# A change to a kernel

A Trainium2 kernel in raw Bass. Each change is traced through the code before it is run; then its result is given, and at the end why.

## The inputs

From the reference program:

~~~python
D_MODEL = 1024
BATCH = 1
SEQ = 128
DEPTH = 2
DEC_BATCH = 1
DEC_SEQ = 256
PAST_LEN = 128
GRID_W = 64
A_HEADS = 4
A_DH = 64
A_DV = 128
B_HEADS = 8
B_DH = 64
NA_ROWS = 8
NA_COLS = 16
C_HEADS = 4
C_DK = 64
C_DV = 128
RET_CHUNK = 128
N_BRANCH = 3
N_EXPERTS = 16
EXPERT_FF = 1024
EC_FACTOR = 2
ROPE_BASE = 10000.0
EPS = 1e-6
Q_BLOCK = 128
NEG_INF = -1e30
A_QK = A_HEADS * 2 * A_DH
A_V = A_HEADS * A_DV
B_W = B_HEADS * B_DH
C_QK = C_HEADS * C_DK
C_V = C_HEADS * C_DV
D_IN = 2 * A_QK + A_V + 3 * B_W + 2 * C_QK + 2 * C_V + N_BRANCH * D_MODEL
kernel_name = 'hybrid_diffusion_trunk_step'
~~~

The reference program's inputs, by name, type and shape:

~~~text
x_prompt: float32 [1, 128, 1024]
x_sample: float32 [1, 256, 1024]
cache_a_k: float32 [1, 2, 128, 4, 2, 64]
cache_a_v: float32 [1, 2, 128, 4, 128]
cache_b_k: float32 [1, 2, 128, 8, 64]
cache_b_v: float32 [1, 2, 128, 8, 64]
state_c_fwd: float32 [1, 2, 4, 64, 128]
state_c_bwd: float32 [1, 2, 4, 64, 128]
c: float32 [1, 1024]
c_ctx: float32 [1024]
w_mod: float32 [2, 1024, 6144]
b_mod: float32 [2, 6144]
norm_mix: float32 [2, 1024]
norm_ffn: float32 [2, 1024]
w_in: float32 [2, 1024, 7680]
diff_lambda: float32 [2, 4, 64]
diff_norm: float32 [2, 512]
na_rpb: float32 [2, 8, 15, 31]
ret_decay: float32 [2, 2, 4]
ret_norm: float32 [2, 512]
w_proj_a: float32 [2, 512, 1024]
w_proj_b: float32 [2, 512, 1024]
w_proj_c: float32 [2, 512, 1024]
w_out: float32 [2, 1024, 1024]
w_router: float32 [2, 1024, 16]
w_exp_gate: float32 [2, 16, 1024, 1024]
w_exp_up: float32 [2, 16, 1024, 1024]
w_exp_down: float32 [2, 16, 1024, 1024]
norm_final: float32 [1024]
~~~

## The kernel

This version passes the check below. Parts that the changes do not touch are left out, as marked.

~~~python
import math
from contextlib import ExitStack
import numpy as np
import concourse.bass as bass
from concourse import mybir
F32 = mybir.dt.float32
ALU = mybir.AluOpType
ACT = mybir.ActivationFunctionType
AX_X = mybir.AxisListType.X
P = 128
D = 1024
KD = D // P
NBLK = 3
T = NBLK * P
CTX = slice(0, P)
LAT = slice(P, T)
DEPTH = 2
GRID_W = 64
# ... lines 19 to 22 left out
NE = 16
CAP_CTX = 2 * P // NE
CAP_LAT = 2 * (T - P) // NE
HALF = P // 2
QUAD = 4
QUADS = NE // QUAD
SLOTS = 32
ROWS = CAP_LAT + CAP_CTX
EPS = 1e-6
SCALE = 64 ** -0.5
NEG = -1e30
SLAB = 512
RING = 4
EXPERT_SLABS = 6
EXPERT_BUFFERS = 9
# ... lines 38 to 43 stand in the diff
_at = 0
for _name, _width in (("ident", P), ("ones", P), ("eps", 1), ("one", 1), ("slot", SLOTS), ("gather_experts", NE),
                      ("cos", 2 * P), ("sin", 2 * P), ("below", P), ("above", P), ("is_below", P), ("is_above", P),
                      ("since", P), ("until", P), ("k_until", 1), ("k_since", 1), ("window", GRID_W)):
    CONST_AT[_name] = (_at, _at + _width)
# ... lines 49 to 52 left out
SPARE = 3
assert CONST_HEAD % 2 == 0 and CONST_COLS - CONST_HEAD + SCALARS >= 3 * SLAB
# ... lines 55 to 89 left out
    layer = np.zeros((DEPTH, 2), np.float32)
    for l in range(DEPTH):
        lam_init = 0.8 - 0.6 * math.exp(-0.3 * l)
        layer[l] = lam_init, 1.0 - lam_init
    return t, layer
def build(nc, x_in, cvec, cache_kT, cache_v, state_in_dram, w_mod, layer_vectors, layer_scalars,
          w_in, rpb_bias, w_pa, w_pb, w_pc, w_out, w_router, w_gate, w_up, w_down, norm_final, const_in,
          y_out, new_ak, new_av, new_bk, new_bv, new_sf, new_sb):
# ... lines 98 to 100 left out
    with ctx:
        ring = sb("ring", [P, RING, KD, SLAB])
        xT = sb("xT", [P, KD, T])
        hT = sb("hT", [P, KD, T])
# ... lines 105 to 112 left out
        final_gain = sb("final_gain", [P, KD])
        square_mem = sb("square", [P, T + SLAB])
        square = square_mem[:, 0:2 * T].rearrange("p (u t) -> p u t", u=2)
        rs = sb("rs", [P, T])
# ... lines 117 to 156 left out
        v_rows = dense[:, 24 * T:24 * T + 9 * SLAB].rearrange("p (m b e) -> p m b e", m=3, b=NBLK)
        assert 24 * T + 9 * SLAB <= DENSE
        vc_rows = merged.rearrange("p k t -> p (k t)")[:, 0:2 * SLAB]
        av_c = merged.rearrange("p k t -> p (k t)")[:, 0:SLAB]
        bv_c = merged.rearrange("p k t -> p (k t)")[:, SLAB:2 * SLAB]
        bias1 = merged.rearrange("p k t -> p (k t)")[:, 2 * SLAB:6 * SLAB].rearrange("p (h n) -> p h n", h=HEADS_B)
        bias = [bias0, bias1]
        ctx_state = bias0.rearrange("p h n -> p (h n)")[:, 0:SLAB].rearrange("p (d c e) -> p d c e", d=2, c=2)
# ... lines 165 to 174 left out
        x_rows = hT[:].rearrange("p k t -> p (k t)").rearrange("p (b d) -> p b d", b=NBLK)
# ... lines 176 to 187 left out
        xgT = dense[:, 4096:4096 + KD * QUAD * ROWS + 16]
        xgT_by_slot = xgT[:, 0:KD * QUAD * ROWS].rearrange("p (k s) -> p k s", s=ROWS)
        assert 4096 + KD * QUAD * ROWS + 16 == DENSE - 8192
        pick = tmp[:, 0, :].rearrange("p (b e s) -> p b e s", b=NBLK, e=QUAD)
        pick_g = tmp[:, 1, :].rearrange("p (b e s) -> p b e s", b=NBLK, e=QUAD)
        pick_gT = rs[:]
        act = flat(state0)
        hid = flat(state1)
        squared = [square[:, 0, :], square[:, 1, :], tmp[:, 1, :], act[:, 0:T]]
# ... lines 197 to 202 stand in the diff
        slot_of = routing[:, NBLK * NE:2 * NBLK * NE].rearrange("p (b e) -> p b e", b=NBLK)
        best = decay_t[:].rearrange("p a h -> p (a h)")[:, 0:16]
        left = square[:, 0, :]
        chosen = square[:, 1, :]
        place = tmp[:, 0, :]
        psum = ctx.enter_context(nc.psum_tensor("psum", [P, 8, SLAB], F32))
        Z = [0, 1]
        S = [2, 3]
        TR = [4, 7]
# ... lines 212 to 217 stand in the diff
            counts.append((s, per_layer))
            return s
        counts = []
        def from_layer(layer):
            def at(s, n):
                return layer * [k for other, k in counts if other is s][0] + n
            return at
        slab_in = [sem(f"slab_in{i}") for i in range(RING)]
        slab_rest = [sem(f"slab_rest{i}") for i in range(RING)]
# ... lines 227 to 233 stand in the diff
        head_in = sem("head_in")
        const_in_sb = sem("const_in_sb")
        vec_in = sem("vec_in")
        small_in = sem("small_in", 16)
        act_link = sem("act_link")
        dve_link = sem("dve_link")
        pool_link = sem("pool_link")
        c_ready = sem("c_ready")
# ... lines 242 to 247 stand in the diff
        values_in = sem("values_in", 16)
        state_in = sem("state_in", 16)
        bias_in = sem("bias_in", 32)
        stored = sem("stored", 32)
# ... lines 252 to 335 left out
        pick_ready = sem("pick_ready", QUADS)
        pick_g_ready = sem("pick_g_ready", QUADS)
        xg_full = sem("xg_full", 4 * QUADS)
        xg_act = sem("xg_act", 2 * QUADS)
        xg_dve = sem("xg_dve", 2 * QUADS)
        ht_full = sem("ht_full", NE)
        ht_read = sem("ht_read", NE)
        pgT_full = sem("pgT_full", QUADS)
        pgT_read = sem("pgT_read", QUADS)
# ... lines 345 to 348 left out
        down_full = sem("down_full", 2 * NE)
        down_act = sem("down_act", NE + 1)
        down_dve = sem("down_dve", NE + 1)
        sc_full = sem("sc_full", KD * QUADS)
        sc_read = sem("sc_read", KD * QUADS)
        V, A_, G, M = nc.vector, nc.scalar, nc.gpsimd, nc.tensor
# ... lines 355 to 374 left out
        EXPERT_ORDER = ([(0, s) for s in range(4)]
# ... lines 376 to 453 left out
        BUFFERS = [expert_buffers(l) for l in range(DEPTH)]
# ... lines 455 to 458 left out
        IN_PLACES = [x for i, x in enumerate(EXPERT_ORDER) if i != SPARE]
        OF_BUFFER = [len([i for i in range(len(IN_PLACES)) if i % EXPERT_BUFFERS == b]) for b in range(EXPERT_BUFFERS)]
        decay_cols = decays[:].rearrange("p c t -> p (c t)")
        SPARE_BLOCKS = ([kc_cols[:, n * SLAB:(n + 1) * SLAB] for n in range(2)] + [decay_cols[:, n * SLAB:(n + 1) * SLAB] for n in range(2)]
                        + [hid] + [const[:, CONST_HEAD + n * SLAB:CONST_HEAD + (n + 1) * SLAB] for n in range(3)])
        def expert_landed(l, i):
            return 16 * (l * OF_BUFFER[i % EXPERT_BUFFERS] + i // EXPERT_BUFFERS + 1)
        def last_in_buffer(b):
            return max(i for i in range(len(IN_PLACES)) if i % EXPERT_BUFFERS == b)
        LAST_DOWN = ((NE - 1, 4), (NE - 1, 5))
        assert EXPERT_ORDER[-2:] == list(LAST_DOWN)
        def whole_slab(x):
            return x.rearrange("p k n -> p (k n)").rearrange("p (k n) -> p k n", k=KD)
        def expert_used(l, i):
            e, s = IN_PLACES[i]
            signal = (gate_h, up_h, down_full)[s // 2]
            return signal, from_layer(l)(signal, 2 * e + s % 2 + 1)
# ... lines 476 to 495 left out
        with nc.Block() as block:
            @block.sync
            def _(sp):
                def load_half(layer, n, part):
                    to, of = slab_into(layer, n), slab_source(layer, n)
                    half = to.shape[1] // 2
                    rows = slice(half * part, half * (part + 1))
                    sp.dma_start(to[:, rows], of[:, rows]).then_inc((slab_in, slab_rest)[part][n % RING], 16)
# ... lines 504 to 508 left out
                sp.dma_start(xT[:], x_in).then_inc(x_loaded, 16)
# ... lines 510 to 517 left out
                for layer in range(DEPTH):
                    at = from_layer(layer)
                    def load_expert(i):
                        e, s = IN_PLACES[i]
                        w = (w_gate, w_up, w_down)[s // 2]
                        sp.dma_start(BUFFERS[layer][i % EXPERT_BUFFERS], w[layer, e, s % 2]).then_inc(expert_in[i % EXPERT_BUFFERS], 16)
                    def load_spare():
                        e, s = EXPERT_ORDER[SPARE]
                        cols = w_up[layer, e, s % 2].rearrange("p k n -> p (k n)")
                        sp.wait_ge(br_read, at(br_read, 3 * KD))
                        sp.wait_ge(c_done, at(c_done, HEADS_C))
                        sp.wait_ge(stored, at(stored, 32))
                        at_block = 0
                        for to in (kc_cols, decay_cols, hid, const[:, CONST_HEAD:CONST_HEAD + 3 * SLAB]):
# ... lines 532 to 543 stand in the diff
                            sp.wait_ge(c_done, at(c_done, HEADS_C))
                            sp.wait_ge(ko_st, at(ko_st, 32))
                            sp.wait_ge(v_stored, at(v_stored, 32))
                        elif i == 4:
                            sp.wait_ge(br_full, at(br_full, 3 * KD))
                        elif i == 8:
                            sp.wait_ge(w_full, at(w_full, KD))
                            sp.wait_ge(stored, at(stored, 32))
# ... lines 552 to 555 left out
                    for n in range(after_first if layer == 0 else 0, len(SLABS[layer])):
                        if n == (after_first + 1 if layer == 0 else RING):
                            if layer == 0:
                                sp.dma_start(const[:, CONST_HEAD:CONST_COLS], const_in[:, CONST_HEAD:]).then_inc(const_in_sb, 16)
                                sp.dma_start(final_gain[:], norm_final).then_inc(const_in_sb, 16)
                            else:
                                sp.wait_ge(chunk_ready, layer)
                                sp.wait_ge(sc_full, layer * KD * QUADS)
# ... lines 564 to 577 left out
                        else:
                            signal, count = expert_used(layer - 1, last_in_buffer(ring_position(layer - 1, n % RING)))
                            sp.wait_ge(signal, count)
                        load_slab(layer, n)
                    for c, (l, j) in enumerate(CHAIN[layer]):
                        buffer_free(CHAIN_AT[c])
                        sp.dma_start(whole_slab(BUFFERS[layer][CHAIN_AT[c]]), w_mod[l, j]).then_inc(chain_in[c], 16)
# ... lines 585 to 587 left out
                    e, s = IN_PLACES[SPLIT]
                    w = (w_gate, w_up, w_down)[s // 2][layer, e, s % 2]
                    sp.wait_ge(w_full, at(w_full, KD - 2))
                    sp.dma_start(BUFFERS[layer][SPLIT][:, 0:2], w[:, 0:2]).then_inc(split_in, 16)
                    buffer_free(SPLIT)
                    sp.dma_start(BUFFERS[layer][SPLIT][:, 2:4], w[:, 2:4]).then_inc(expert_in[SPLIT], 16)
                    for i in [8, 3, 4, 5] + list(range(EXPERT_BUFFERS, len(IN_PLACES))):
                        if i in CHAIN_AT[0:len(CHAIN[layer])]:
                            l, j = CHAIN[layer][CHAIN_AT.index(i)]
                            sp.wait_ge(z_full, f_of("mod", l, j) + 1)
                        elif i < EXPERT_BUFFERS:
                            buffer_free(i)
# ... lines 600 to 613 stand in the diff
            def _(pool):
                link = chain(pool, pool_link)
                def add_squares(layer, mixer):
                    at = from_layer(layer)
# ... lines 618 to 624 left out
                for layer in range(DEPTH):
# ... lines 626 to 629 left out
                    link(G.tensor_tensor(in_decay[:], in_decay[:], c_("is_below").unsqueeze(1).to_broadcast(four), ALU.mult))
                    link(G.tensor_tensor(bwd_decay[:], bwd_decay[:], c_("is_above").unsqueeze(1).to_broadcast(four), ALU.mult))
                    G.tensor_tensor(in_decay[:], in_decay[:], bwd_decay[:], ALU.add).then_inc(in_decay_ready, 1)
                    pool.wait_ge(bias_in, at(bias_in, 32))
                    for b in bias:
                        rows = b.rearrange("p h (r c) -> p (h r) c", c=GRID_W)
                        G.tensor_tensor(rows, rows, c_("window").unsqueeze(1).to_broadcast([P, 32, GRID_W]), ALU.add).then_inc(bias_ready, 1)
# ... lines 637 to 640 left out
                    G.memset(xgT[:, KD * QUAD * ROWS:KD * QUAD * ROWS + 16], 0.0).then_inc(rows_zero, 1)
                    add_squares(layer, 1)
                    pool.wait_ge(up_h, at(up_h, 2))
                    for rows in out_ctx:
                        G.memset(rows, 0.0).then_inc(ctx_zero, 1)
                    add_squares(layer + 1, 0)
            @block.tensor
            def _(pe):
                def norm_part(bank, mixer, k, of_layer=None):
# ... lines 650 to 652 left out
                    M.matmul(psum[:, bank, 0:T], ones, squared[k % 4], start=k == added and k < KD - 1, stop=k == KD - 1).then_inc(sq_summed, 1)
                def norm_added(bank, mixer, of_layer=None):
# ... lines 655 to 657 left out
                    M.matmul(psum[:, bank, 0:T], ones, sum_sq, start=added == KD - 1, stop=False)
                def norm_sum(bank, mixer, of_layer=None):
                    l = layer if of_layer is None else of_layer
                    for k in range(ADDED[l, mixer], KD - 1):
                        norm_part(bank, mixer, k, of_layer)
                    norm_added(bank, mixer, of_layer)
                    norm_part(bank, mixer, KD - 1, of_layer)
                pe.wait_ge(c_ready, 1)
                pe.wait_ge(head_in, 16)
                for layer in range(DEPTH):
# ... lines 668 to 682 left out
                    def mod_slab(l, j):
# ... lines 684 to 692 left out
                        bank = bank_free(f)
# ... lines 694 to 714 left out
                    def z_group(l, g):
# ... lines 716 to 720 left out
                        bank = bank_free(f)
# ... lines 722 to 733 left out
                    def a_norm(l, t):
                        f = f_of("norm", l, t)
                        pe.wait_ge(a_sq, at(a_sq, t + 1))
                        M.matmul(psum[:, bank_free(f), 0:T], ones, square[:, t % 2, :], start=True, stop=True).then_inc(z_full, 1)
# ... lines 738 to 883 left out
                    def c_mean(h):
# ... lines 885 to 889 left out
                        M.matmul(psum[:, TR[0], 0:T], ones, c_raw[:, h % 2, :], start=True, stop=True).then_inc(cmean_full, 1)
                    def c_var(h):
# ... lines 892 to 894 left out
                        M.matmul(psum[:, TR[1], 0:T], ones, square[:, h % 2, :], start=True, stop=True).then_inc(cvar_full, 1)
# ... lines 896 to 928 left out
                    for j in range(KD):
# ... lines 930 to 943 left out
                        if j == 1:
# ... lines 945 to 947 left out
                            for k in range(KD):
                                q = k % 4
                                last = M.matmul(psum[32 * q:32 * q + 32, O[0], 0:2], w_r[:, k, :], modT_all[:, layer, 24 + k, :], start=k < 4, stop=k >= 4)
# ... lines 951 to 955 left out
                    norm_added(TR[0], 1)
                    pe.wait_ge(shift_ready, at(shift_ready, 3))
                    M.matmul(psum[:, O[1], 0:NBLK * NE], ones, router_shift.rearrange("p g e -> p (g e)"), start=True, stop=False)
                    router_part(range(4, KD - 1))
                    norm_part(TR[0], 1, KD - 1)
                    router_part(range(KD - 1, KD)).then_inc(lgT_full, 1)
                    def x_transposed(n):
                        b, half = divmod(n, 2)
                        for q in range(4):
                            last = transpose(psum[:, X_BANKS[n], q * P:(q + 1) * P], xT[:, 4 * half + q, b * P:(b + 1) * P])
# ... lines 966 to 968 left out
                    for b in range(NBLK):
                        last = M.matmul(psum[:, O[1], b * NE:(b + 1) * NE], tmp[:, 1, b * P:(b + 1) * P], c_("gather_experts"), start=False, stop=b == NBLK - 1)
                    last.then_inc(lg_full, 1)
                    pe.wait_ge(rs_ready, at(rs_ready, 2))
                    for b in range(NBLK):
                        last = M.matmul(psum[:, TR[0], 2 * b:2 * b + 2], rs[:, b * P:(b + 1) * P], ident[:, 0:2], start=True, stop=True)
# ... lines 975 to 978 left out
                    for b in range(NBLK):
                        last = transpose(psum[0:NE, TR[1], b * P:(b + 1) * P], aff[:, b, :])
# ... lines 981 to 989 left out
                    for b in range(NBLK):
                        last = transpose(psum[:, TR[0], b * NE:(b + 1) * NE], place[0:NE, b * P:(b + 1) * P])
# ... lines 992 to 996 left out
                    def gather(quad):
# ... lines 998 to 1002 left out
                        if quad >= 2:
                            pe.wait_ge(sc_read, at(sc_read, KD * (quad - 1)))
                        for half in range(2):
                            chunks = range(4 * half, 4 * half + 4)
                            for k in chunks:
                                for b in (1, 2):
                                    last = M.matmul(psum[:, XG[half], (k % 4) * P:(k % 4 + 1) * P], x_rows[:, b, k * P:(k + 1) * P],
                                                    pick[:, b].rearrange("p e s -> p (e s)"), start=b == 1, stop=b == 2)
                            last.then_inc(xg_full, 1)
                            for k in chunks:
# ... lines 1013 to 1020 stand in the diff
                            else:
                                i = IN_PLACES.index((expert, s))
                                w = BUFFERS[layer][i % EXPERT_BUFFERS]
                                pe.wait_ge(expert_in[i % EXPERT_BUFFERS], expert_landed(layer, i))
                                if i == SPLIT:
                                    pe.wait_ge(split_in, at(split_in, 16))
                            if expert % QUAD == 0 and s < 2:
                                pe.wait_ge(xg_act, at(xg_act, 2 * (expert // QUAD) + s + 1))
                                pe.wait_ge(xg_dve, at(xg_dve, 2 * (expert // QUAD) + s + 1))
                            for kk in range(KD // 2):
                                k = (s % 2) * (KD // 2) + kk
                                for half in range(2):
                                    last = M.matmul(psum[HALF * half:HALF * (half + 1), bank, :], lhsT(k),
                                                    SPARE_BLOCKS[2 * kk + half] if spare else w[:, kk, half * SLAB:(half + 1) * SLAB], start=k == 0, stop=k == KD - 1)
                            last.then_inc(signal, 1)
                    def gathered_chunk(expert):
                        def chunk(k):
                            at = (k * QUAD + expert % QUAD) * ROWS
                            return xgT[:, at:at + HALF]
                        return chunk
                    def gate_product(expert):
                        if expert >= 1:
                            pe.wait_ge(silu_ready, at(silu_ready, expert))
                        product(expert, 0, S[0], gate_h, gathered_chunk(expert))
                    def up_product(expert):
                        if expert >= 1:
                            pe.wait_ge(hid_ready, at(hid_ready, expert))
                        else:
                            pe.wait_ge(z_read, ALL_FILLERS[layer])
                        product(expert, 2, S[1], up_h, gathered_chunk(expert))
                    def hidden_transposed(expert):
                        pe.wait_ge(hid_ready, at(hid_ready, expert + 1))
                        if expert >= 1:
                            pe.wait_ge(ht_read, at(ht_read, expert))
                        for q in range(4):
                            last = transpose(psum[:, TR[0], q * P:(q + 1) * P], hid[:, q * P:(q + 1) * P])
                        last.then_inc(ht_full, 1)
                    def down_product(expert):
                        pe.wait_ge(ht_read, at(ht_read, expert + 1))
# ... lines 1060 to 1079 stand in the diff
                        pe.wait_ge(pick_g_ready, at(pick_g_ready, quad + 1))
                        if quad >= 1:
                            pe.wait_ge(sc_read, at(sc_read, KD * quad))
                        for b in range(NBLK):
                            last = transpose(psum[:, SC[3], b * P:(b + 1) * P], pick_g[:, b].rearrange("p e s -> p (e s)"))
                        last.then_inc(pgT_full, 1)
                    def scatter(quad):
                        pe.wait_ge(down_act, at(down_act, QUAD * (quad + 1)))
                        pe.wait_ge(down_dve, at(down_dve, QUAD * (quad + 1)))
                        pe.wait_ge(pgT_read, at(pgT_read, quad + 1))
                        if quad + 1 < QUADS:
                            pe.wait_ge(xg_act, at(xg_act, 2 * (quad + 2)))
                            pe.wait_ge(xg_dve, at(xg_dve, 2 * (quad + 2)))
                        for n in range(KD):
                            if quad == QUADS - 1 and n == 4:
                                pe.wait_ge(down_act, at(down_act, NE + 1))
                                pe.wait_ge(down_dve, at(down_dve, NE + 1))
                            if n >= 4:
                                pe.wait_ge(sc_read, at(sc_read, KD * quad + n - 3))
                            cols = slice((n % 4) * P, (n % 4 + 1) * P)
                            M.matmul(psum[:, SC[n % 4], CTX], out_ctx[n // 4][:, cols], pick_gT[:, CTX], start=True, stop=True)
                            M.matmul(psum[:, SC[n % 4], LAT], out_lat[n // 4][:, cols], pick_gT[:, LAT], start=True, stop=True).then_inc(sc_full, 1)
                    gather(0)
                    gate_product(0)
                    up_product(0)
                    for e in range(NE):
# ... lines 1106 to 1112 stand in the diff
                            picks_transposed(quad)
                        if e + 1 < NE:
                            up_product(e + 1)
                        if nth == 2 and quad + 1 < QUADS:
# ... lines 1117 to 1120 left out
                    scatter(QUADS - 1)
                norm_sum(TR[0], 0, DEPTH)
            @block.scalar
            def _(sc):
                link = chain(sc, act_link)
                def squares(layer, mixer):
                    at = from_layer(layer)
                    first = mixer * KD
                    for k in range(KD):
                        if mixer:
                            sc.wait_ge(w_read, at(w_read, k + 1))
                        elif layer:
                            sc.wait_ge(sc_read, at(sc_read, 0) - KD + k + 1)
# ... lines 1134 to 1137 left out
                        A_.activation(squared[k % 4], xT[:, k, :], ACT.Square).then_inc(sq_ready, 1)
# ... lines 1139 to 1144 left out
                for layer in range(DEPTH):
                    at = from_layer(layer)
                    modT, scale_mix, scale_ffn = modT_all[:, layer], scale_mix_all[:, layer], scale_ffn_all[:, layer]
                    def inverse_rms(bank, n):
                        sc.wait_ge(sq_summed, summed_by(layer, n - 1) + KD - ADDED[layer, n - 1])
                        link(A_.activation(rs[:], psum[:, bank, 0:T], ACT.Ln, scale=1.0 / D, bias=c_("eps")))
                        A_.activation(rs[:], rs[:], ACT.Exp, scale=-0.5).then_inc(rs_ready, 1)
                    def modulate(first, last):
                        for k in range(first, last):
                            if k not in DVE_MODULATES:
                                sc.wait_ge(norm_mul, at(norm_mul, k + 1))
                                for g, cols in enumerate((CTX, LAT)):
                                    last = A_.activation(hT[:, k, cols], hT[:, k, cols], ACT.Identity,
                                                         bias=modT[:, k, g:g + 1], scale=scale_mix[:, k, g:g + 1])
                                last.then_inc(h_act, 1)
                    def read_mod(l, j):
# ... lines 1161 to 1166 left out
                        A_.activation(mod_rows(l, j), psum[:, filler_bank(f), :], ACT.Copy).then_inc(z_read, 1)
                    def read_modT(l, j):
                        f = f_of("modT", l, j)
                        sc.wait_ge(z_full, f + 1)
                        A_.activation(mod_parts(j).rearrange("p (c q g) -> p c q g", c=4, q=4),
                                      psum[:, filler_bank(f), :].rearrange("p (c q w) -> p c q w", c=4, q=4)[:, :, :, 0:2],
                                      ACT.Copy).then_inc(z_read, 1)
                    def read_z(l, g):
# ... lines 1175 to 1177 left out
                        if kind == "rows":
                            mixer = {2: 0, 5: 1, 7: 2}[slab]
                            A_.activation(v_rows[:, mixer, j, :], psum[:, filler_bank(f), :], ACT.Copy).then_inc(z_read, 1)
                        else:
                            chunk = {0: AQ, 1: AK, 3: BQ, 4: BK, 6: CQ, 8: CG}[slab] + j
                            s = SCALE if chunk in (CK, CK + 1) else 1.0
                            A_.activation(zT[:, chunk, :], psum[:, filler_bank(f), 0:T], ACT.Copy, scale=s).then_inc(z_read, 1)
                    def read_norm(l, t):
# ... lines 1186 to 1189 left out
                        A_.activation(tmp[:, t % 2, :], psum[:, Z[f % 2], 0:T], ACT.Ln, scale=1.0 / P, bias=c_("eps")).then_inc(z_read, 1)
                        sc.wait_ge(z_read, f + 1)
                        A_.activation(tmp[:, t % 2, :], tmp[:, t % 2, :], ACT.Exp, scale=-0.5).then_inc(nrs, 1)
# ... lines 1193 to 1259 left out
                    def read_pT(n):
# ... lines 1261 to 1264 left out
                        A_.activation(probsT[:, n % 2, 0, 0:keys], psum[:, TR[0], 0:keys], ACT.Copy).then_inc(pT_act, 1)
                    def read_o(n):
                        mixer, u = divmod(n, UNITS)
                        if u % NBLK == NBLK - 1:
                            c = u // NBLK
                            sc.wait_ge(o_full, at(o_full, n + 1))
                            A_.activation(zT[:, (AQ, BQ)[mixer] + c, :], psum[:, O[c % 2], 0:T], ACT.Copy).then_inc(o_read, 1)
# ... lines 1272 to 1298 left out
                    A_.activation(cg_sig, zT[:, CG:CG + 4, :].rearrange("p c t -> p (c t)"), ACT.Exp, scale=-1.0).then_inc(cg_exp, 1)
                    sc.wait_ge(st_full, at(st_full, 1))
                    A_.activation(ctx_state.rearrange("p d c e -> p (d c e)"), psum[:, TR[0], :], ACT.Copy).then_inc(st_ev, 1)
                    sc.wait_ge(st_ev, at(st_ev, 1))
                    for d, out in enumerate((new_sf, new_sb)):
                        sc.dma_start(out[layer].rearrange("(c i) k e -> (i k) c e", c=2), ctx_state[:, d]).then_inc(stored, 16)
                    for m in range(3 * KD):
# ... lines 1306 to 1309 left out
                        if 3 <= m <= HEADS_C + 2:
# ... lines 1311 to 1314 left out
                            A_.activation(c_rs[:, h % 2, :], psum[:, TR[1], 0:T], ACT.Ln, scale=1.0 / P, bias=c_("eps")).then_inc(crs, 1)
                            sc.wait_ge(crs, at(crs, h + 1))
                            A_.activation(c_rs[:, h % 2, :], c_rs[:, h % 2, :], ACT.Exp, scale=-0.5).then_inc(crs_read, 1)
                        if 1 <= m <= HEADS_C:
# ... lines 1319 to 1322 left out
                            A_.activation(c_raw[:, h % 2, :], psum[:, O[h % 2], 0:T], ACT.Copy).then_inc(co_read, 1)
# ... lines 1324 to 1326 left out
                        A_.activation(gate_e[m % 2], psum[:, Z[1], 0:T], ACT.Exp, scale=-1.0).then_inc(gate_exp, 1)
                    squares(layer, 1)
                    inverse_rms(TR[0], 2)
# ... lines 1330 to 1333 left out
                    A_.activation(rs_columns, psum[:, TR[0], 0:6], ACT.Copy).then_inc(rs_col_read, 1)
                    def read_x(n):
# ... lines 1336 to 1338 left out
                        A_.activation(x_rows[:, b, (n % 2) * 512:(n % 2 + 1) * 512], psum[:, X_BANKS[n], :], ACT.Copy,
                                      scale=rs_columns[:, 2 * b:2 * b + 1]).then_inc(hr_ev, 1)
# ... lines 1341 to 1343 left out
                    sc.wait_ge(stored, at(stored, 32))
                    A_.preload_act_table(ACT.Silu)
                    read(CHAIN_FILL[layer][EARLY_CHAIN[layer]:])
                    def read_gathered(quad):
                        for part in range(2):
                            sc.wait_ge(xg_full, at(xg_full, 4 * quad + 2 * part + 1))
                            for q in range(4):
                                k = 4 * part + q
                                last = A_.activation(xgT_by_slot[:, QUAD * k:QUAD * (k + 1), 0:CAP_LAT],
                                                     psum[:, XG[part], q * P:(q + 1) * P].rearrange("p (e s) -> p e s", s=CAP_LAT), ACT.Identity,
                                                     bias=modT[:, 24 + k, 1:2], scale=scale_ffn[:, k, 1:2])
                            last.then_inc(xg_act, 1)
                    def silu(expert):
                        sc.wait_ge(gate_h, at(gate_h, 2 * expert + 2))
                        if expert >= 1:
                            sc.wait_ge(hid_ready, at(hid_ready, expert))
                        A_.activation(act, psum[:, S[0], :], ACT.Silu).then_inc(silu_ready, 1)
                    read_gathered(0)
                    silu(0)
                    for e in range(NE):
                        quad, nth = divmod(e, QUAD)
                        if e + 1 < NE:
                            silu(e + 1)
# ... lines 1367 to 1374 stand in the diff
                            break
                        sc.wait_ge(down_full, at(down_full, 2 * e + 2))
                        for half in range(2):
                            last = A_.activation(out_lat[half][SLOTS * nth:SLOTS * (nth + 1)], psum[HALF * half:HALF * half + CAP_LAT, TR[1], :], ACT.Copy)
                        last.then_inc(down_act, 1)
                    for part in range(2):
                        sc.wait_ge(down_full, at(down_full, 2 * NE - 1 + part))
# ... lines 1382 to 1390 stand in the diff
            @block.vector
            def _(dve):
                then = chain(dve, dve_link)
                steps = [0, 0]
                def finish_mods(l, first, last):
# ... lines 1396 to 1401 left out
                    then(V.tensor_tensor(modT_all[:, l, cols, :], modT_all[:, l, cols, :],
                                         vecT_all[:, l, cols].unsqueeze(2).to_broadcast([P, n, 2]), ALU.add))
# ... lines 1404 to 1408 left out
                def finish_scale(l, out, rows, gain, chunks=slice(0, KD)):
                    n = chunks.stop - chunks.start
                    return V.scalar_tensor_tensor(out=out[:, l, chunks], in0=modT_all[:, l, rows, :], scalar=1.0,
                                                  in1=vecT_all[:, l, gain].unsqueeze(2).to_broadcast([P, n, 2]), op0=ALU.add, op1=ALU.mult)
                dve.wait_ge(head_in, 16)
                dve.wait_ge(x_loaded, 16)
                for layer in range(DEPTH):
                    at = from_layer(layer)
                    modT, scale_mix, scale_ffn, vecT = modT_all[:, layer], scale_mix_all[:, layer], scale_ffn_all[:, layer], vecT_all[:, layer]
                    def normed():
                        dve.wait_ge(rs_ready, at(rs_ready, 1))
                        def modulated(chunks):
                            for k in chunks:
                                dve.wait_ge(norm_mul, at(norm_mul, k + 1))
                                for g, cols in enumerate((CTX, LAT)):
                                    last = V.tensor_scalar(hT[:, k, cols], hT[:, k, cols], scale_mix[:, k, g:g + 1], modT[:, k, g:g + 1],
                                                           ALU.mult, ALU.add)
                                last.then_inc(h_dve, 1)
                        for k in range(KD):
                            V.tensor_tensor(hT[:, k, :], xT[:, k, :], rs[:], ALU.mult).then_inc(norm_mul, 1)
# ... lines 1429 to 1439 left out
                    def decays():
# ... lines 1441 to 1443 left out
                        prod = rs[:, 0:P].rearrange("p (a d) -> p a d", a=2)
# ... lines 1445 to 1504 left out
                    for t in range(A_STEPS):
# ... lines 1506 to 1508 left out
                        if 1 <= t <= UNITS:
# ... lines 1510 to 1513 left out
                            V.tensor_copy(probsT[:, n % 2, 1, 0:keys], psum[:, TR[1], 0:keys]).then_inc(pT_dve, 1)
# ... lines 1515 to 1522 left out
                    for kind, (b, d) in enumerate(((0, 0), (0, 1), (1, 0), (2, 1))):
                        rows = psum[:, S[b // 2], (b % 2) * 2 * P:(b % 2 + 1) * 2 * P].rearrange("p (h e) -> p h e", h=4)
                        V.tensor_tensor(k_dec[:, kind, :].rearrange("p (h e) -> p h e", h=4), rows,
                                        k_decay[:, d, :].unsqueeze(2).to_broadcast(heads), ALU.mult).then_inc(kr_ev, 1)
                    for d in range(2):
                        for c in range(2):
                            V.tensor_tensor(q_dec[:, d, c, :].rearrange("p (b t) -> p b t", b=2),
                                            zT[:, CQ + c, LAT].rearrange("p (b t) -> p b t", b=2),
                                            q_decay[:, d, c, :].unsqueeze(1).to_broadcast([P, 2, P]), ALU.mult).then_inc(qd_ready, 1)
# ... lines 1532 to 1542 left out
                    for m in range(3 * KD):
                        branch, j = divmod(m, KD)
                        if m < HEADS_C:
# ... lines 1546 to 1549 left out
                            V.tensor_tensor(att[:, m % 2, :].rearrange("p (b t) -> p b t", b=NBLK),
                                            psum[:, S[m % 2], 0:T].rearrange("p (b t) -> p b t", b=NBLK),
                                            in_decay[:, m, :].unsqueeze(1).to_broadcast(blocks), ALU.mult).then_inc(att_ready, 1)
# ... lines 1553 to 1579 left out
                    for g in range(2):
                        V.tensor_tensor(router_scaled[:, g], w_r[:], scale_ffn[:, :, g].unsqueeze(2).to_broadcast([P, KD, 32]), ALU.mult).then_inc(router_ready, 1)
# ... lines 1582 to 1598 left out
                    V.tensor_tensor(tmp[:, 1, CTX], psum[:, O[0], CTX], rs[:, CTX], ALU.mult).then_inc(lgT_read, 1)
                    V.tensor_tensor(tmp[:, 1, LAT], psum[:, TR[1], LAT], rs[:, LAT], ALU.mult).then_inc(lgT_read, 1)
# ... lines 1601 to 1605 left out
                    V.tensor_tensor(aff, logits, per_block[:, 0:3].unsqueeze(2).to_broadcast(wide), ALU.subtract).then_inc(lg_max, 1)
# ... lines 1607 to 1609 left out
                    V.tensor_tensor(aff, aff, per_block[:, 8:11].unsqueeze(2).to_broadcast(wide), ALU.mult).then_inc(aff_ready, 1)
                    dve.wait_ge(affT_full, at(affT_full, 1))
                    rows = slice(0, NE)
# ... lines 1613 to 1635 left out
                    for part, (cols, cap) in enumerate(parts):
                        wait_for(part)
                        V.tensor_tensor(place[rows, cols], place[rows, cols], chosen[rows, cols], ALU.mult).then_inc(slots_ready, 1)
                    dve.wait_ge(slots_tr, at(slots_tr, 1))
                    V.tensor_copy(slot_of, psum[:, TR[0], 0:NBLK * NE].rearrange("p (b e) -> p b e", b=NBLK)).then_inc(slots_ev, 1)
                    dve.wait_ge(slots_ev, at(slots_ev, 1))
                    dve.wait_ge(rows_zero, at(rows_zero, 1))
                    def choose(quad):
# ... lines 1644 to 1648 left out
                        V.tensor_tensor(pick, c_("slot").unsqueeze(1).unsqueeze(1).to_broadcast(shape),
                                        slot_of[:, :, experts].unsqueeze(3).to_broadcast(shape), ALU.is_equal).then_inc(pick_ready, 1)
                        dve.wait_ge(pick_ready, at(pick_ready, quad + 1))
                        V.tensor_tensor(pick_g, pick, aff[:, :, experts].unsqueeze(3).to_broadcast(shape), ALU.mult).then_inc(pick_g_ready, 1)
                    def read_gathered(quad):
                        for part in range(2):
                            dve.wait_ge(xg_full, at(xg_full, 4 * quad + 2 * part + 2))
                            for q in range(4):
                                k = 4 * part + q
                                last = V.tensor_scalar(xgT_by_slot[:, QUAD * k:QUAD * (k + 1), CAP_LAT:ROWS],
                                                       psum[:, XG[2 + part], q * HALF:(q + 1) * HALF].rearrange("p (e s) -> p e s", s=CAP_CTX),
                                                       scale_ffn[:, k, 0:1], modT[:, 24 + k, 0:1], ALU.mult, ALU.add)
                            last.then_inc(xg_dve, 1)
                    def gated(expert):
                        dve.wait_ge(silu_ready, at(silu_ready, expert + 1))
                        dve.wait_ge(up_h, at(up_h, 2 * expert + 2))
                        if expert >= 1:
                            dve.wait_ge(ht_full, at(ht_full, expert))
                        V.tensor_tensor(hid, act, psum[:, S[1], :], ALU.mult).then_inc(hid_ready, 1)
                    def residual(quad):
                        for n in range(KD):
                            dve.wait_ge(sc_full, at(sc_full, KD * quad + n + 1))
                            for g, cols in enumerate((CTX, LAT)):
                                last = V.scalar_tensor_tensor(out=xT[:, n, cols], in0=psum[:, SC[n % 4], cols], scalar=modT[:, 40 + n, g:g + 1],
                                                              in1=xT[:, n, cols], op0=ALU.mult, op1=ALU.add)
                            last.then_inc(sc_read, 1)
# ... lines 1675 to 1677 left out
                    for e in range(NE):
# ... lines 1679 to 1686 left out
                        if nth == 1:
                            dve.wait_ge(pgT_full, at(pgT_full, quad + 1))
                            V.tensor_copy(pick_gT, psum[:, SC[3], 0:T]).then_inc(pgT_read, 1)
                            if quad + 1 < QUADS:
# ... lines 1691 to 1693 left out
                        if nth == 2 and quad + 1 < QUADS:
# ... lines 1695 to 1697 left out
                        dve.wait_ge(down_full, at(down_full, 2 * e + 2))
                        if e == 0:
                            dve.wait_ge(ctx_zero, at(ctx_zero, 2))
                        for half in range(2):
                            last = V.tensor_copy(out_ctx[half][SLOTS * nth:SLOTS * nth + CAP_CTX], psum[HALF * half + CAP_LAT:HALF * half + ROWS, TR[1], :])
                        last.then_inc(down_dve, 1)
                    for part in range(2):
                        dve.wait_ge(down_full, at(down_full, 2 * NE - 1 + part))
# ... lines 1706 to 1718 stand in the diff
         ("new_c_bwd", (1, DEPTH, HEADS_C, 64, 128))]
def kernel(**inputs):
    import numpy as _np
    import concourse.bacc as _bacc
# ... lines 1723 to 1736 left out
    w_in_cols[:, :, 0:2 * SLAB] = w_in_cols[:, :, 0:2 * SLAB].reshape(DEPTH, D, 16, 64)[..., ROPE_ORDER].reshape(DEPTH, D, 2 * SLAB)
# ... lines 1738 to 1744 left out
    def slabs(w, n):
        d, rows, cols = w.shape
        return w.reshape(d, rows // P, P, n, cols // n).transpose(0, 3, 2, 1, 4)
    def expert_slabs(w):
        return w.reshape(DEPTH, NE, 2, KD // 2, P, D).transpose(0, 1, 2, 4, 3, 5)
    def down_slabs(w):
        rows = _np.array(expert_slabs(w))
        columns = w[:, NE - 1].reshape(DEPTH, KD, P, 2, SLAB).transpose(0, 3, 2, 1, 4)
        rows[:, NE - 1] = columns.reshape(DEPTH, 2, P, KD // 2, D)
        return rows
    def out_slabs(w):
        columns = w.reshape(DEPTH, KD, P, 2, 2, SLAB // 2).transpose(0, 3, 2, 4, 1, 5)
        return columns.reshape(DEPTH, 2, P, KD, SLAB)
    feeds = [
# ... lines 1759 to 1771 left out
        ("w_up", expert_slabs(a["w_exp_up"])), ("w_down", down_slabs(a["w_exp_down"])),
# ... lines 1773 to 1796 left out
~~~

## The check

Each version is built for the chip and then run in the instruction-level simulator with its race detector on. The run must end, and the outputs must be finite and agree with the reference within bounds. A version can fail by a data race, a semaphore race, a deadlock, NaN or inf, wrong values, a read of memory that it has not written, or a refusal by the build. The simulator fills memory that was never written with NaN and refuses most reads of bytes that still belong to an earlier tile.

## Change 1, to the kernel above

~~~diff
--- before.py
+++ after.py
@@ -38,6 +38,7 @@
 CHAIN_MODS = 3
 ADDED = {(0, 0): 4, (0, 1): 7, (1, 0): 4, (1, 1): 7, (2, 0): 4}
 BEGUN = (4, 2)
+GAIN_BY_ACT = (6, 7)
 DVE_MODULATES = (3, 6, 7)
 DENSE = 3 * KD * SLAB + 1552
 CONST_AT = {}
@@ -197,6 +198,7 @@
         router_scaled = flat(hT)[:, 0:2 * KD * 32].rearrange("p (g k e) -> p g k e", g=2, k=KD)
         router_shift = w_r[:].rearrange("p k e -> p (k e)")[:, 0:NBLK * NE].rearrange("p (g e) -> p g e", g=NBLK)
         hidT = square_mem[:, T:T + SLAB].rearrange("p (q h s) -> p q h s", q=4, h=2)
+        last_hidT = act.rearrange("p (q h s) -> p q h s", q=4, h=2)
         out_lat = [kc_cols[:, half * SLAB:(half + 1) * SLAB] for half in range(2)]
         out_ctx = [flat(q_decay), flat(in_decay)]
         aff = routing[:, 0:NBLK * NE].rearrange("p (b e) -> p b e", b=NBLK)
@@ -212,6 +214,7 @@
         O = [5, 6]
         X_BANKS = S + Z + O
         XG = [Z[0], Z[1], O[0], O[1]]
+        LAST_BANKS = [S[1], TR[0]]
         SC = [Z[0], Z[1], O[0], O[1]]
         def sem(name, per_layer=0):
             s = ctx.enter_context(nc.semaphore(name))
@@ -227,7 +230,7 @@
         spare_in = sem("spare_in", 64)
         split_in = sem("split_in", 16)
         expert_in = [sem(f"expert_in{i}") for i in range(EXPERT_BUFFERS)]
-        last_rest = sem("last_rest", 16)
+        last_rest = [sem(f"last_rest{i}", 16) for i in range(2)]
         chain_in = [sem(f"chain_in{i}") for i in range(CHAIN_MODS)]
         rows_in = sem("rows_in")
         x_loaded = sem("x_loaded")
@@ -242,6 +245,8 @@
         z_full = sem("z_full")
         z_read = sem("z_read")
         y_ready = sem("y_ready")
+        y_act = sem("y_act")
+        y_dve = sem("y_dve")
         top_link = [sem("top_link_ctx"), sem("top_link_lat")]
         router_in = sem("router_in", 16)
         keys_in = sem("keys_in", 16)
@@ -532,12 +537,12 @@
                             width = to.shape[1]
                             sp.dma_start(to, cols[:, at_block:at_block + width]).then_inc(spare_in, 16)
                             at_block += width
-                    def load_last():
+                    def load_last(i):
+                        part = i - (len(IN_PLACES) - 2)
                         for half in range(2):
-                            i = len(IN_PLACES) - 1
                             rows = slice(half * KD // 2, (half + 1) * KD // 2)
-                            signal = (expert_in[i % EXPERT_BUFFERS], last_rest)[half]
-                            sp.dma_start(whole_slab(BUFFERS[layer][i % EXPERT_BUFFERS])[:, rows], whole_slab(w_down[layer, NE - 1, 1])[:, rows]).then_inc(signal, 16)
+                            signal = (expert_in[i % EXPERT_BUFFERS], last_rest[part])[half]
+                            sp.dma_start(whole_slab(BUFFERS[layer][i % EXPERT_BUFFERS])[:, rows], whole_slab(w_down[layer, NE - 1, part])[:, rows]).then_inc(signal, 16)
                     EARLY = 3
                     def buffer_free(i):
                         if i < EARLY:
@@ -600,14 +605,14 @@
                         else:
                             signal, count = expert_used(layer, i - EXPERT_BUFFERS)
                             sp.wait_ge(signal, count)
-                        if i == len(IN_PLACES) - 1:
-                            load_last()
+                        if i >= len(IN_PLACES) - 2:
+                            load_last(i)
                         else:
                             load_expert(i)
-                for k in range(KD):
-                    sp.wait_ge(y_ready, k + 1)
-                    sp.dma_start(y_out[:, k, :], xT[:, k, :]).then_inc(stored, 16)
-                sp.wait_ge(stored, 32 * DEPTH + 16 * KD)
+                for n in range(KD // 2):
+                    sp.wait_ge(y_ready, n + 1)
+                    sp.dma_start(y_out[:, 2 * n:2 * n + 2, :], hT[:, 2 * n:2 * n + 2, :]).then_inc(stored, 16)
+                sp.wait_ge(stored, 32 * DEPTH + 8 * KD)
                 sp.wait_ge(v_stored, 32 * DEPTH)
                 sp.wait_ge(ko_st, 32 * DEPTH)
             @block.gpsimd
@@ -1013,8 +1018,10 @@
                                 last = M.matmul(psum[:, XG[2 + half], (k % 4) * HALF:(k % 4 + 1) * HALF], x_rows[:, 0, k * P:(k + 1) * P],
                                                 pick[:, 0, :, 0:CAP_CTX], start=True, stop=True)
                             last.then_inc(xg_full, 1)
-                    def product(expert, s0, bank, signal, lhsT):
+                    def product(expert, s0, bank, signal, lhsT, between=None):
                         for s in (s0, s0 + 1):
+                            if between and s > s0:
+                                between()
                             spare = EXPERT_ORDER[SPARE] == (expert, s)
                             if spare:
                                 pe.wait_ge(spare_in, at(spare_in, 64))
@@ -1060,20 +1067,19 @@
                         if expert >= 1:
                             pe.wait_ge(down_act, at(down_act, expert))
                             pe.wait_ge(down_dve, at(down_dve, expert))
-                        product(expert, 4, TR[1], down_full, lambda k: hidT[:, k % 4, k // 4, :])
+                        product(expert, 4, TR[1], down_full, lambda k: hidT[:, k % 4, k // 4, :],
+                                (lambda: hidden_transposed(NE - 1)) if expert == NE - 2 else None)
                     def last_down_product():
                         pe.wait_ge(ht_read, at(ht_read, NE))
-                        pe.wait_ge(down_act, at(down_act, NE - 1))
-                        pe.wait_ge(down_dve, at(down_dve, NE - 1))
                         for part in range(2):
                             i = IN_PLACES.index(LAST_DOWN[part])
                             w = whole_slab(BUFFERS[layer][i % EXPERT_BUFFERS])
                             pe.wait_ge(expert_in[i % EXPERT_BUFFERS], expert_landed(layer, i))
                             for k in range(KD):
-                                if part and k == KD // 2:
-                                    pe.wait_ge(last_rest, at(last_rest, 16))
+                                if k == KD // 2:
+                                    pe.wait_ge(last_rest[part], at(last_rest[part], 16))
                                 for side in range(2):
-                                    last = M.matmul(psum[HALF * side:HALF * (side + 1), TR[1 - part], 0:SLAB // 2], hidT[:, k % 4, k // 4, :],
+                                    last = M.matmul(psum[HALF * side:HALF * (side + 1), LAST_BANKS[part], 0:SLAB // 2], last_hidT[:, k % 4, k // 4, :],
                                                     w[:, k, side * SLAB // 2:(side + 1) * SLAB // 2], start=k == 0, stop=k == KD - 1)
                             last.then_inc(down_full, 1)
                     def picks_transposed(quad):
@@ -1106,7 +1112,8 @@
                         quad, nth = divmod(e, QUAD)
                         if e + 1 < NE:
                             gate_product(e + 1)
-                        hidden_transposed(e)
+                        if e + 1 < NE:
+                            hidden_transposed(e)
                         if nth == 0 and quad:
                             scatter(quad - 1)
                         if nth == 1:
@@ -1367,8 +1374,12 @@
                         if e + 2 == NE:
                             sc.wait_ge(silu_ready, at(silu_ready, NE))
                             A_.preload_act_table_set("natural_log_exp_and_others")
-                        sc.wait_ge(ht_full, at(ht_full, e + 1))
-                        A_.activation(hidT.rearrange("p q h s -> p (q h s)"), psum[:, TR[0], :], ACT.Copy).then_inc(ht_read, 1)
+                        if e + 1 < NE:
+                            sc.wait_ge(ht_full, at(ht_full, e + 1))
+                            A_.activation(hidT.rearrange("p q h s -> p (q h s)"), psum[:, TR[0], :], ACT.Copy).then_inc(ht_read, 1)
+                        if e + 2 == NE:
+                            sc.wait_ge(ht_full, at(ht_full, NE))
+                            A_.activation(act, psum[:, TR[0], :], ACT.Copy).then_inc(ht_read, 1)
                         if nth == 2 and quad + 1 < QUADS:
                             read_gathered(quad + 1)
                         if e + 1 == NE:
@@ -1382,9 +1393,11 @@
                         for side in range(2):
                             cols = slice(side * SLAB // 2, (side + 1) * SLAB // 2)
                             last = A_.activation(out_lat[part][SLOTS * (QUAD - 1):SLOTS * QUAD, cols],
-                                                 psum[HALF * side:HALF * side + CAP_LAT, TR[1 - part], 0:SLAB // 2], ACT.Copy)
+                                                 psum[HALF * side:HALF * side + CAP_LAT, LAST_BANKS[part], 0:SLAB // 2], ACT.Copy)
                         last.then_inc(down_act, 1)
                     squares(layer + 1, 0)
+                for k in GAIN_BY_ACT:
+                    A_.activation(hT[:, k, :], xT[:, k, :], ACT.Copy, scale=final_gain[:, k:k + 1]).then_inc(y_act, 1)
                 sc.wait_ge(sq_summed, summed_by(DEPTH, 1))
                 link(A_.activation(rs[:], psum[:, TR[0], 0:T], ACT.Ln, scale=1.0 / D, bias=c_("eps")))
                 A_.activation(rs[:], rs[:], ACT.Exp, scale=-0.5).then_inc(rs_ready, 1)
@@ -1706,13 +1719,18 @@
                         for side in range(2):
                             cols = slice(side * SLAB // 2, (side + 1) * SLAB // 2)
                             last = V.tensor_copy(out_ctx[part][SLOTS * (QUAD - 1):SLOTS * (QUAD - 1) + CAP_CTX, cols],
-                                                 psum[HALF * side + CAP_LAT:HALF * side + ROWS, TR[1 - part], 0:SLAB // 2])
+                                                 psum[HALF * side + CAP_LAT:HALF * side + ROWS, LAST_BANKS[part], 0:SLAB // 2])
                         last.then_inc(down_dve, 1)
                     residual(QUADS - 1)
+                for k in range(KD - len(GAIN_BY_ACT)):
+                    V.tensor_scalar(hT[:, k, :], xT[:, k, :], final_gain[:, k:k + 1], None, ALU.mult).then_inc(y_dve, 1)
                 dve.wait_ge(rs_ready, 2 * DEPTH + 1)
-                for k in range(KD):
-                    V.scalar_tensor_tensor(out=xT[:, k, :], in0=xT[:, k, :], scalar=final_gain[:, k:k + 1], in1=rs[:],
-                                           op0=ALU.mult, op1=ALU.mult).then_inc(y_ready, 1)
+                dve.wait_ge(y_dve, KD - len(GAIN_BY_ACT))
+                for n in range(KD // 2):
+                    if 2 * n + 2 > KD - len(GAIN_BY_ACT):
+                        dve.wait_ge(y_act, 2 * n + 2 - KD + len(GAIN_BY_ACT))
+                    pair = hT[:, 2 * n:2 * n + 2, :]
+                    V.tensor_tensor(pair, pair, rs[:].unsqueeze(1).to_broadcast([P, 2, T]), ALU.mult).then_inc(y_ready, 1)
 _OUTS = [("y_prompt", (1, P, D)), ("y_sample", (1, T - P, D)), ("new_a_k", (1, DEPTH, P, HEADS_A, 2, 64)),
          ("new_a_v", (1, DEPTH, P, HEADS_A, 128)), ("new_b_k", (1, DEPTH, P, HEADS_B, 64)),
          ("new_b_v", (1, DEPTH, P, HEADS_B, 64)), ("new_c_fwd", (1, DEPTH, HEADS_C, 64, 128)),
~~~

### Trace

1. Hunks in order.
   - `GAIN_BY_ACT = (6, 7)` is a constant.
   - `last_hidT` is a view of `act` (`flat(state0)`).
   - `LAST_BANKS = [S[1], TR[0]]` is banks 3 and 4.
   - `last_rest` becomes two semaphores, and `y_act` and `y_dve` are new.
   - `load_last(i)` covers the last two slabs in halves.
   - SP stores y from `hT` in four pairs.
   - `product` gains `between`.
   - `down_product(14)` runs `hidden_transposed(15)` between its two slabs.
   - `last_down_product` drops two waits, reads `act` and writes banks 3 and 4.
   - The PE loop skips the transpose at e=15.
   - ACT copies transpose 15 into `act` at e=14.
   - The ACT and DVE tail reads change bank.
   - The final gain goes to `hT` on ACT (k=6,7) and DVE (k=0..5), and then the pairs are multiplied by `rs`.

2. Loads. `IN_PLACES` has 96-1 = 95 entries, so the last two are i=93 and 94, with buffers 3 and 4 (mod 9). The assert on `EXPERT_ORDER[-2:]` makes them (15,4) and (15,5), so part = i-93 is 0 and 1, equal to `s % 2`. Buffer 3 holds i=3,12,...,93, which is 11 loads. `expert_landed(l,93)` is 16*(11l+11). Only the first half increments `expert_in`, so that count is unchanged. The second half posts `last_rest[part]`, 16 per layer, and PE waits for it at k=4 before it reads rows 4 to 7. Could next-layer traffic overwrite a half still landing? The reuse wait is `down_full`, which PE raises only after both waits. `down_slabs` already lays out both parts of expert 15 by columns, and the old part-0 matmul read the same `whole_slab` view.

3. PE order at e=14. It issues `gate_product(15)`, `hidden_transposed(14)` and `up_product(15)`, then the down product. The call of the down product is in left-out lines 1117 to 1120. Within it come slab 4, `hidden_transposed(15)` and slab 5. The transpose waits for `hid_ready` 16 and `ht_read` 15. The second was already needed by `down_product(14)`.

4. Does the `hid_ready` 16 wait close a cycle? `gated(15)` needs `silu_ready` 16, `up_h` 32 and `ht_full` 15. All three are raised before slab 4 of the down product, as long as ACT reaches `silu(15)`, which stands at the top of ACT's iteration 14. DVE's call of `gated(e + 1)` is in left-out lines. The printed end of the iteration goes straight from `down_dve` to the next trip, so the call stands before the `down_full` wait of 2e+2 = 30. DVE therefore does not need slab 5 before `gated(15)`.

5. ACT at e=14. `silu(15)`, the preload, the wait for `ht_full` 15 and the copy to `hidT` give `ht_read` 15. Then comes the wait for `ht_full` 16 and the copy to `act`, giving `ht_read` 16. PE needs `ht_read` 15, `down_act` 14 and `down_dve` 14 to get to the transpose, and iteration 13 supplies the last two. ACT waits for `down_full` 30 only afterwards, so no loop forms. At e=15 ACT skips the copy and breaks. The total of `ht_read` is 16.

6. Is `act` free at that copy? Its reader is `gated(15)`. `ht_full` 16 follows PE's wait for `hid_ready` 16, so the read is over. The write by `silu(15)` is closed by ACT's wait for `silu_ready` NE. Slab 5 of `down_product(14)` still reads `hidT`, which nobody rewrites in the meantime. That is the purpose of the separate target.

7. `act` also serves as `squared[3]`. ACT's `squares(layer + 1, 0)` overwrites it at k=3. ACT has by then waited for `down_full` 2*NE-1+1 = 32, raised by the last matmul that reads `last_hidT`. The Trainium skill's TensorE page says matmuls complete in program order, so part 0 is finished too. A state load into `state0` for the next layer already has to come after these squares. Layout: `act` is 512 wide, split 4 x 2 x 64 exactly as `hidT`, so `last_hidT[:, k % 4, k // 4, :]` is [P,64].

8. PSUM. Transpose 15 writes bank 4 while the group in bank 7 is open. `has_written` clearing stays within the bank, as the PSUM skill page states, so slab 5 still accumulates. Bank 4's previous reader is the copy of transpose 14, closed by `ht_read` 15.

9. The removed waits were for `down_act` and `down_dve` NE-1, which guarded bank 7. The last product no longer touches bank 7. Part 0 writes bank 3, whose last reader is `gated(15)`, covered by PE's own `hid_ready` 16 wait. Part 1 writes bank 4, last read by ACT's copy to `act`, covered by `ht_read` 16. While PE writes bank 4, ACT and DVE read bank 3. In bank 3 ACT takes partitions 0-31 and 64-95, DVE 32-47 and 96-111, which are separate quadrants.

10. After that, the norm matmul goes to bank 4 and the next layer uses bank 3. `scatter(3)` waits at n=4 for `down_act` and `down_dve` of NE+1 = 17 (15 plus two parts), so both tail readers are done. For n<4 the wait of 16 is 15 plus part 0, matching `out_lat[0]` and `out_ctx[0]`.

11. Final gain on ACT. `xT` 6 and 7 must be final. `squares(DEPTH, 0)` waits for `sc_read` 64-8+k+1, and k=7 gives 64, the last residual. Is `hT` still read as `x_rows`? The last gather precedes `down_full` 32 in PE order, so all its reads are over. ACT `Copy` with a [P,1] scale has the form `read_x` already uses.

12. Was `final_gain` loaded? The wait on `const_in_sb` is not in the printed lines. The old final read on DVE had only `rs_ready` before it, so the arrival was established earlier. DVE's early use now precedes that last `rs_ready`, but the load is in layer 0, two layers before. ACT also inherits DVE's order through `sc_read`. The placement of the hidden wait is a small residual risk.

13. DVE tail. Six `tensor_scalar` operations write `hT` 0..5 and raise `y_dve` to 6 = KD-2. Their sources `xT` are this engine's residual results: `xT[:, 0]` to `xT[:, 5]` are at least two residual steps back, and n=6 and 7 intervene. `dve.wait_ge(y_dve, 6)` closes the same-engine read-after-write. Pair n=2 has 6 > 6 false. Pair n=3 waits for `y_act` 8-8+2 = 2, which covers chunks 6 and 7. `rs` broadcast to [P,2,T] matches `pair`, all in SBUF. Value: xT*gain*rs, the same product.

14. Stores. `y_ready` reaches 4 and SP waits for 1..4. Four DMAs add 64 = 8*KD, so the last wait 32*DEPTH+8*KD is exact. Nothing writes `hT` after its pair's store begins. `xT` is no longer written, so ACT's squares have no new conflict.

15. Three semaphores are added. The whole count is not visible.

16. Forecast: no fault stands out, and a pass is expected. The riskiest new access is ACT's copy of transpose 15 into `act`. It is closed by `sc.wait_ge(ht_full, at(ht_full, NE))`, behind PE's `hid_ready` wait, and its reuse by `down_full` 32. What remains is the hidden placement of `gated(e + 1)` and of the `const_in_sb` wait.

Verdict before the run: it passes the check (chance of passing: 87 in 100).

### Result

The version failed with a data race.

~~~text
RaceCondition: Single-core race (core 0)
READ(xT) without proper synchronization with prior op WRITE(xT) which is DVE instruction #1219, but this READ is only synchronized with DVE instructions through #1218.
Prior Instruction I-10300 : DVE TensorScalarPtr wait:S[sc_full]>=61 out=[dt.float32@xT_set+1536:[[3072, 128], [1, 128]]] in=[dt.float32@psum_set:[[4096, 128], [1, 128]], dt.float32@modT_set+184:[[192, 128], [1, 1]], dt.float32@xT_set+1536:[[3072, 128], [1, 128]]] op0=AluOpType.mult reverse0=False op1=AluOpType.add reverse1=False apply_transpose=False is_tensor_scalar_addr=False is_scalar_tensor_tensor=True is_tensor_tensor_scan=False negate_second_output=False 
Current Instruction I-10315 : DVE TensorScalarPtr out=[dt.float32@hT_set+1536:[[3072, 128], [1, 384]]] in=[dt.float32@xT_set+1536:[[3072, 128], [1, 384]], dt.float32@final_gain_set+4:[[8, 128], [1, 1]]] op0=AluOpType.mult reverse0=False op1=AluOpType.bypass reverse1=False apply_transpose=False is_tensor_scalar_addr=False is_scalar_tensor_tensor=False is_tensor_tensor_scan=False negate_second_output=False  update:S[y_dve]++1
~~~

## Trying a fix

The message names the CTX write of `xT` chunk 4 by `residual(3)` (offset 1536 = 4*384; `sc_full` 61 = 32+24+5) as DVE #1219. The new `V.tensor_scalar` for k=4 reads it, ordered only through #1218, likely the LAT write of chunk 3. The last `sc_full` wait, for 64, is raised by PE after its own wait for `sc_read` 32+24+7-3 = 60. That proves residual steps 0 to 3 complete, so chunks 0 to 3 are safe; 4 and 5 have only queue order, and intervening instructions in step 13 do not replace a wait. The change set this off by moving the gain ahead of `rs_ready`. The repair must prove chunks 4 and 5 written. One wait for `sc_read` 2*8*4 = 64 before the loop covers both. ACT already reaches 64 in `squares` before its chunks.

~~~diff
--- before.py
+++ after.py
@@ -1723,4 +1723,5 @@
                         last.then_inc(down_dve, 1)
                     residual(QUADS - 1)
+                dve.wait_ge(sc_read, DEPTH * KD * QUADS)
                 for k in range(KD - len(GAIN_BY_ACT)):
                     V.tensor_scalar(hT[:, k, :], xT[:, k, :], final_gain[:, k:k + 1], None, ALU.mult).then_inc(y_dve, 1)
~~~

`residual(3)` in the last layer raises `sc_read` to exactly 64 before this wait, and no later increment exists, so the wait orders every residual write and cannot deadlock. It adds no semaphore or memory. The later pair products keep their `y_dve` and `y_act` waits, and the store total stays 128. The remaining risk is a second fault in the tail that the first one hid, such as ACT's unprinted ordering for `final_gain`; it weighs little. Chance of passing: 91 in 100.

The patched version passed the check.

The run confirms that the race is gone and that ACT's ordering for `final_gain` raised no second fault; the patched version was not run on a chip. The patch cures the fault and keeps the change. It orders a little more than needed: chunks 0 to 3 were already covered, chunk 4 needs only 61 and chunk 5 only 62. No other place needs mending.

## Why change 1 failed

The deciding rule, from the message and the Trainium skill's VectorE page, is that program order on DVE does not order a read after a write. Before the change the `rs_ready` wait, behind ACT's squares and their `sc_read` waits, protected the `xT` reads. On a chip the same page measured the stale read gone with one intervening DVE op. Here eleven stand between writer and reader, so harm is unlikely (not run).

The trace in hindsight. Step 13 went wrong. It named this very read-after-write, then cleared it by distance: "at least two residual steps back, and n=6 and 7 intervene". Next it said that `dve.wait_ge(y_dve, 6)` "closes the same-engine read-after-write". That wait stands after the `xT` reads and orders only the `hT` pair products. Distance was taken for synchronization.

The printed code gave the answer in PE's wait `at(sc_read, KD * quad + n - 3)`. The deleted loop read `xT` after the `rs_ready` wait, and that protection was never listed as lost, although step 12 saw that DVE's early use "now precedes that last `rs_ready`".

Step 16 named ACT's copy into `act` as the riskiest access, while the exposed one was DVE's read of `xT`. The patched version adds one wait ahead of that read.

To carry over. When a same-engine read moves ahead of a wait, work out which writer's completion the remaining waits prove, chunk by chunk with real semaphore values. For this checker, intervening instructions do not count as a wait.
